# A change to a kernel

A Trainium2 kernel in raw Bass. Each change is traced through the code before it is run; then its result is given, and at the end why.

## The inputs

From the reference program:

~~~python
D_MODEL = 1024
BATCH = 1
SEQ = 1024
DEPTH = 1
N_MEM = 256
D_MIX = D_MODEL
D_A = D_MIX // 4
D_B = D_MIX // 4
D_C = D_MIX // 2
H_A = 4
H_B = 4
H_C = 4
DH_A = D_A // H_A
DH_B = D_B // H_B
DH_C = D_C // H_C
CHUNK = 128
CONV_B = 31
CONV_C = 4
CONV_F = 3
N_XHEADS = 4
DH_X = D_MODEL // N_XHEADS
D_FF = ((8 * D_MODEL // 3 + 255) // 256) * 256
D_IN = 2 * D_A + 2 * D_B + 2 * D_C + 2 * H_C
RMS_EPS = 1e-6
LN_EPS = 1e-5
CHUNK_2 = 64
D_MIX_2 = D_MODEL
SWA_HEAD_DIM = 64
SWA_HEADS = (D_MIX_2 // 2) // SWA_HEAD_DIM
SWA_KV_HEADS = 2
SWA_WIDTH = SWA_HEADS * SWA_HEAD_DIM
SWA_KV_WIDTH = SWA_KV_HEADS * SWA_HEAD_DIM
WINDOW = 128
WINDOW_CHUNKS = WINDOW // CHUNK_2
HGRN_HEAD_DIM = 128
HGRN_WIDTH = D_MIX_2 - SWA_WIDTH
HGRN_HEADS = HGRN_WIDTH // HGRN_HEAD_DIM
IN_SIZES = (SWA_WIDTH, SWA_KV_WIDTH, SWA_KV_WIDTH,
            HGRN_WIDTH, HGRN_WIDTH, HGRN_WIDTH, HGRN_WIDTH)
D_IN_2 = sum(IN_SIZES)
IN_SPLITS = [int(v) for v in np.cumsum(IN_SIZES)[:-1]]
def setup_inputs(seed=0):
    out = dict(first_inputs(seed))
    for name, value in second_inputs(seed + 1).items():
        if name != "x":
            out[name + "_2"] = value
    return out
def setup_inputs(seed=0):
    import zlib
    import numpy as np
    out = dict(_drawn_inputs(seed))
    spreads = {}
    factors = {'b_igate': 42.587,
     'ln_a_g': 8.0,
     'ln_a_b': 8.0,
     'conv_b_b': 2.668,
     'gn_b_g': 5.74,
     'gn_b_b': 4.96,
     'conv_c_b': 2.8,
     'hn_c_g': 5.831,
     'skip_c': 8.0,
     'norm_x_g': 8.0,
     'norm_mem_g': 8.0,
     'norm_ffn_g': 3.353,
     'conv_f_b': 4.245,
     'sinks_2': 64.0,
     'hgrn_lb_2': 6.256}
    for name, (base, spread) in spreads.items():
        noise = np.random.default_rng([zlib.crc32(name.encode()), seed]).standard_normal(out[name].shape)
        drawn = base * np.exp(spread * noise) if base else spread * noise
        out[name] = __import__('jax').numpy.asarray(drawn.astype(out[name].dtype))
    for name, factor in factors.items():
        out[name] = (out[name] * factor).astype(out[name].dtype)
    return out
~~~

## The kernel

This version passes the check below. Parts that the changes do not touch are left out, as marked.

~~~python
from contextlib import ExitStack
import numpy as np
import concourse.bass as bass
from concourse import mybir
F32 = mybir.dt.float32
F32R = mybir.dt.float32r
U32 = mybir.dt.uint32
ACT = mybir.ActivationFunctionType
ALU = mybir.AluOpType
AX = mybir.AxisListType.X
P = 128
T = 1024
D = 1024
KT = D // P
HALF = 512
CH = 128
NCH = T // CH
# ... lines 18 to 20 left out
NH = 4
# ... lines 22 to 29 left out
BLOCK0, PROD0 = {}, {}
# ... lines 31 to 62 left out
        self.eng, self.sem, self.n, self.turn = eng, sem, 0, 0
    def link(self, ins):
        ins.then_inc(self.sem, 1)
        self.n += 1
        self.eng.wait_ge(self.sem, self.turn + self.n)
    def enter(self, i, first, per):
        self.turn, self.start, self.per = (i - first) * per, self.n, per
    def leave(self, trips):
        assert self.n - self.start == self.per, self.n - self.start
        self.n, self.turn = self.start + trips * self.per, 0
def program(nc, ap):
    ctx = ExitStack()
    with ctx:
        semaphores = {}
        def s(name):
            if name not in semaphores:
                semaphores[name] = ctx.enter_context(nc.semaphore(name))
            return semaphores[name]
# ... lines 81 to 101 left out
        act_hi = place("act_hi", [P, KT, T], F32R)
        act_lo = place("act_lo", [P, KT, T], F32R)
# ... lines 104 to 106 left out
        W = place("work", [P, FT, T])
        TMP = place("tmp", [P, 4, T])
        rstd = place("rstd", [P, T])
        cst = place("cst", [P, NKEPT])
        phase = place("phase", [P, 512])
        cols = place("cols", [P, NCOLS])
        small = place("small", [P, 64])
        epsc = place("epsc", [P, 4])
# ... lines 115 to 120 left out
        hi_as_f32 = act_hi[:, :, :].bitcast(F32)
        lo_free = place("lo_free", [P, 4, T], over="act_lo", offset=4 * T)
        hi_free = place("hi_free", [P, 4, T], over="act_hi", offset=4 * T)
        G = ctx.enter_context(nc.psum_tensor("products", [P, 2, T], F32))
        N = ctx.enter_context(nc.psum_tensor("others", [P, 2, T], F32))
# ... lines 126 to 131 left out
        def col(name, k):
            return cols[:, COL[name] + k:COL[name] + k + 1]
        Wc = W[:, :, :].rearrange("p k (c t) -> p k c t", t=CH)
# ... lines 135 to 137 left out
        Tc = TMP[:, :, :].rearrange("p k (c t) -> p k c t", t=CH)
        flat = W[:, :, :].rearrange("p k t -> p (k t)")
        tflat = TMP[:, :, :].rearrange("p k t -> p (k t)")
        sq = [TMP[:, 0, :], TMP[:, 1, :]]
        ssum, root = TMP[:, 2, :], TMP[:, 3, :]
        ident, ones, blk = const("ident"), const("ones"), const("blk")
# ... lines 144 to 147 left out
        heads = lambda v: v.rearrange("p (h t) -> p h t", h=NH)
        xcs, xvs, qT, qw, kT, kw, Wt, Pm = (heads(ml(n)) for n in range(8))
        winter, emm, Et, dn = (heads(ml(8 + n)) for n in range(4))
        vt = ml(12, 2).rearrange("p (h t) -> p h t", h=NH)
        Cst = ml(14, 2).rearrange("p (h t) -> p h t", h=NH)
        sel = phase[:, :].rearrange("p (h t) -> p h t", h=NH)
# ... lines 154 to 157 left out
        Gf = G[:, :, :].rearrange("p a t -> p (a t)")
        Nf = N[:, :, :].rearrange("p a t -> p (a t)")
        Gb = [heads(Gf[:, 512 * n:512 * n + 512]) for n in range(4)]
        Nb = [heads(Nf[:, 512 * n:512 * n + 512]) for n in range(4)]
        z2_tile = [20, 21, 16, 17, 18, 19, 4, 5, 6, 7, 0, 1, 2, 3, 8, 9, 10, 11, 12, 13, 14, 15]
        z2_slots = [G[:, 0, :], G[:, 1, :], N[:, 1, :]] + [G[:, (n + 1) % 2, :] for n in range(3, 22)]
        sw_prob = [TMP[:, 0, :], TMP[:, 1, :]]
        sw_pT = TMP[:, 2, :]
# ... lines 166 to 183 stand in the diff
        std_slots = [N[:, 0, :], N[:, 1, :], G[:, 0, :], G[:, 1, :]]
        mix_jobs = [(ones, 256, [W[:, 10, :], W[:, 11, :]]), (blk, 64, [W[:, 2, :]]), (blk, 64, [W[:, 3, :]])]
        hn_jobs = [(ones, P, [W[:, 4 + n, :]]) for n in range(4)]
        gm_tokens = hi_free[:, 2:4, :].rearrange("p a t -> p (a t)")
        block = ctx.enter_context(nc.Block())
        @block.sync
        def _(sp):
# ... lines 191 to 210 left out
        def _(pool):
# ... lines 212 to 214 left out
            def split(b, turn, slot, low_only=False):
                if low_only:
                    pool.wait_ge(s("kv_high"), low_only(b) + 1)
                else:
                    pool.wait_ge(s(f"weights_loaded{slot}"), 16 * (turn + 1))
# ... lines 220 to 224 left out
                pool.tensor_tensor(w_lo[:, slot, :], w_raw[:, slot, :], w_hi[:, slot, :].bitcast(F32),
                                   ALU.subtract).then_inc(s("weights_split"), 1)
# ... lines 227 to 249 left out
            for k in range(KT):
                pool.wait_ge(s("px_y"), k + 1)
                pool.tensor_tensor(W[:, k, :], W[:, k, :], W[:, 8 + k, :], ALU.add).then_inc(s("px_h"), 1)
            split_blocks(BLOCK0["ffn2"] + 2, NBLOCKS)
            for k in range(1, KT, 2):
                pool.wait_ge(s("pf_y"), k + 1)
                pool.tensor_tensor(W[:, k, :], W[:, k, :], W[:, 8 + k, :], ALU.add).then_inc(s("pf_h_odd"), 1)
        @block.tensor
        def _(pe):
# ... lines 259 to 293 left out
            def gemm(name, n, ready, hi=act_hi, lo=act_lo, width=T, after_two=None, beside=None):
                b, p = BLOCK0[name], PROD0[name]
                peel = 2 + n % 2
                for j in range(peel):
                    project(b + j, p + j, (b + j) % 2, G[:, (p + j) % 2, :], hi, lo, width, ready if j == 0 else None,
                            beside if j == 0 else None)
                    if j == 1 and after_two:
                        after_two()
                with pe.Fori(peel, n, 2) as i:
                    for j in range(2):
                        project(i + (b + j), i + (p + j), (b + peel + j) % 2, G[:, (p + peel + j) % 2, :], hi, lo, width)
# ... lines 305 to 413 left out
            def memory_sums(x):
                def run():
                    pe.wait_ge(s(x + "_mem_sq"), 1)
                    for k in range(KT):
                        last = pe.matmul(N[:, 1, 0:MEM], ones, flat[:, 12 * T + k * MEM:12 * T + (k + 1) * MEM],
                                         start=(k == 0), stop=(k == KT - 1))
                    last.then_inc(s(x + "_mem_sums"), 1)
                return run
            def cross(x):
# ... lines 423 to 425 left out
                def scores(c, slot):
                    pe.wait_ge(s("xa_q_staged"), c + 1 + XA0[x])
                    for h in range(NH):
                        for k in range(2):
                            last = pe.matmul(score_slots[slot][:, MEM * h:MEM * (h + 1)], qs[slot][:, 2 * h + k, :],
                                             keys[:, 2 * h + k, :], start=(k == 0), stop=(k == 1))
                    last.then_inc(s("xa_scores"), 1)
# ... lines 433 to 488 left out
            def total(out, tile):
# ... lines 490 to 492 left out
                last.then_inc(s("fin_totals"), 1)
            def window_scores(u):
                i = u // 4
                pe.wait_ge(s("evacuated"), PROD0["z2"] + 3 + i)
# ... lines 497 to 510 left out
            def window_turn(u):
                pe.wait_ge(s("sw_probs"), u + 1)
                if u:
                    pe.wait_ge(s("sw_out"), u)
# ... lines 515 to 518 left out
                last.then_inc(s("sw_turned"), 1)
            def window_values(u):
# ... lines 521 to 530 left out
                last.then_inc(s("sw_pv"), 1)
            def turn_values():
                pe.wait_ge(s("evacuated"), PROD0["z2"] + 3)
                for c in range(NCH):
                    last = pe.transpose(sw_turn[:, c * CH:(c + 1) * CH], W[:, 21, c * CH:(c + 1) * CH], ident)
                last.then_inc(s("sw_v_turned"), 1)
            def z2():
                b, p = BLOCK0["z2"], PROD0["z2"]
                def beside(n):
                    def run(k):
                        if k == 1 and n == 3:
                            turn_values()
                        if k == 2 and n < 19:
                            window_scores(n - 3)
                        if k == 4 and 4 <= n < 20:
# ... lines 546 to 551 stand in the diff
                    project(b + n, p + n, (b + n) % 2, z2_slots[n], act_hi, act_lo, T, "z2" if n == 0 else None,
                            beside(n) if n >= 3 else None, free=free)
                    if n == 1:
                        pe.wait_ge(s("evacuated"), p)
                        pe.wait_ge(s("fin_sum"), KT)
                        total(N[:, 0, :], fin_sum)
                    if n == 2:
# ... lines 559 to 620 stand in the diff
                                          [(s("cb_done"), 2), (s("evacuated"), PROD0["out1"])]])
            gmlp()
            mlstm()
            pe.wait_ge(s("ml_kept"), NCH + 1)
            standardize("hn", hn_jobs, [[(s("ml_h"), NCH + 1)]] * 4)
            pe.wait_ge(s("std_root"), STD0["hn"][0] + 1)
            gemm("out1", 8, lambda k: (s("y1_lo"), max(4, k + 1)), after_two=memory_sums("1"))
            def attention(x):
                gemm("k" + x, 8, "m" + x, m_hi, m_lo, MEM)
                value_gemm("v" + x)
                gemm("q" + x, 8, "q" + x, after_two=norm_sums("q" + x))
                cross(x)
                pe.wait_ge(s("xa_o_lo"), NCH + 1 + XA0[x])
                gemm("xo" + x, 8, None)
            attention("1")
            ffn("ffn1")
            z2()
# ... lines 638 to 651 stand in the diff
            ffn("ffn2")
            norm_sums("pf")()
        @block.scalar
        def _(act):
            chain = Chain(act, s("act_chain"))
            def apart():
                act.wait_ge(s("consts"), 32)
            def squares(name, src, ready, before_last=None):
                for k in range(KT):
# ... lines 661 to 665 left out
                    act.activation(sq[k % 2], src(k), ACT.Square).then_inc(s("squares"), 1)
            def roots(name):
                act.wait_ge(*norm("token_sums", name, 1, 1))
                chain.link(act.activation(root, N[:, 0, :], ACT.Ln, bias=epsc[:, 0:1], scale=1.0 / D))
                act.activation(rstd[:, :], root, ACT.Exp, scale=-0.5).then_inc(s("roots"), 1)
            def weights_high(x, n):
# ... lines 672 to 674 left out
                act.activation(w_hi[:, b % 2, :], w_raw[:, b % 2, :], ACT.Copy).then_inc(s("kv_high"), 1)
            def split_high(name, src, gain, ready=None, beside=None):
                for k in range(KT):
# ... lines 678 to 681 left out
                    act.activation(act_hi[:, k, :], src(k), ACT.Identity, scale=col(gain, k)).then_inc(s("operand_hi"), 1)
            def standardize(name, jobs):
                job0, done = STD0[name]
                for t in range(sum(len(tiles) for _, _, tiles in jobs)):
                    act.wait_ge(s("std_centred"), done + t + 1)
                    tile = [tile for _, _, tiles in jobs for tile in tiles][t]
                    act.activation(hi_free[:, t, :], tile, ACT.Square).then_inc(s("std_sq"), 1)
# ... lines 689 to 691 left out
                for n in range(len(jobs)):
                    act.activation(lo_free[:, n, :], lo_free[:, n, :], ACT.Exp, scale=-0.5).then_inc(s("std_root"), 1)
# ... lines 694 to 707 left out
            for k in range(KT):
                act.wait_ge(s(f"x_in{k}"), 16)
                act.activation(act_hi[:, k, :], W[:, k, :], ACT.Identity, scale=col("mix1", k)).then_inc(s("operand_hi"), 1)
                if k >= 2:
                    act.wait_ge(*norm("squares_summed", "z1", k - 1))
                act.activation(sq[k % 2], W[:, k, :], ACT.Square).then_inc(s("squares"), 1)
# ... lines 714 to 719 left out
            act.activation(rowE[0:NH, :], rowE[0:NH, :], ACT.Ln, bias=1.0).then_inc(s("row_log"), 1)
            for n in range(2):
                act.wait_ge(s("evacuated"), E0 + 4 + n)
# ... lines 723 to 726 left out
            for n in range(4):
                act.wait_ge(s("evacuated"), E0 + 10 + n)
# ... lines 729 to 794 left out
            def cross(x):
# ... lines 796 to 808 left out
                def chunk(c, slot, ahead=3):
                    act.wait_ge(s("xa_turned"), c + 1 + XA0[x])
                    act.activation(pT, N[:, 1, :], ACT.Copy).then_inc(s("xa_pT"), 1)
# ... lines 812 to 819 left out
                act.wait_ge(s("evacuated"), PROD0["xo" + x])
# ... lines 821 to 829 left out
            def ffn(name, two_tile_function):
                def hidden(c):
# ... lines 832 to 840 left out
                    for j in range(2):
                        act.wait_ge(s("ff_hidden"), 2 * c + j + 1 + FF0[name])
                        act.activation(g_hi[:, j, :], W[:, 16 + j, :], ACT.Copy).then_inc(s("ff_g_hi"), 1)
# ... lines 844 to 864 left out
            for k in range(KT):
                act.wait_ge(s("evacuated"), PROD0["z2"] - KT + k + 1)
                act.activation(act_hi[:, k, :], W[:, k, :], ACT.Identity, scale=fold[:, k:k + 1]).then_inc(s("operand_hi"), 1)
                act.activation(fin_sq(k), W[:, k, :], ACT.Square).then_inc(s("fin_squares"), 1)
                load(ap["parked"][:, k, :], W[:, k, :], "parked")
            load(phase[:, :], ap["consts"][:, CST["hg_reset"]:CST["hg_reset"] + 512], "phase2_in")
            def window_exponentials(u):
                o = 20 * (u % 2)
                act.wait_ge(s("sw_negmax"), u + 1)
                for n in range(4):
                    act.activation(sw_prob[u % 2][:, n * 256:(n + 1) * 256], sw_prob[u % 2][:, n * 256:(n + 1) * 256], ACT.Exp,
                                   bias=small[:, o + 8 + n:o + 9 + n], accum_out=small[:, o + 12 + n:o + 13 + n])
                act.activation(small[:, o + 16:o + 20], small[:, o + 4:o + 8], ACT.Exp).then_inc(s("sw_exps"), 1)
            def turned_probs(u):
                act.wait_ge(s("sw_turned"), u + 1)
                if u:
                    act.wait_ge(s("sw_pv"), u)
                act.activation(sw_pT, sw_turn, ACT.Copy).then_inc(s("sw_pT"), 1)
            def window_out(u):
                act.wait_ge(s("sw_pv"), u + 1)
                at = slice((u % 4) * 256, (u % 4) * 256 + 256)
# ... lines 886 to 892 stand in the diff
            chain.link(act.activation(fin_root, N[:, 0, :], ACT.Ln, bias=epsc[:, 2:3], scale=1.0 / D))
            act.activation(z2_scale, fin_root, ACT.Exp, scale=-0.5).then_inc(s("fin_roots"), 1)
            act.wait_ge(s("lb_diff"), 1)
            act.activation(small[:, 48:52], small[:, 48:52], ACT.Exp).then_inc(s("lb_exp"), 1)
            act.wait_ge(s("fin_totals"), 2)
            act.wait_ge(s("fin_roots"), 1)
            chain.link(act.activation(fin_root, N[:, 0, :], ACT.Ln, bias=epsc[:, 0:1], scale=1.0 / D))
            act.activation(fin_root, fin_root, ACT.Exp, scale=-0.5).then_inc(s("fin_roots"), 1)
            act.wait_ge(s("fin_roots"), 2)
            load(parked_scale, fin_root, "scale_out")
# ... lines 903 to 970 stand in the diff
            def post(name, nxt, gain, src_done, before_last=None, beside=None):
                squares(name, y_tile, src_done, before_last)
                roots(name)
                for k in range(KT):
                    if beside:
                        beside(k)
                    act.wait_ge(s(name + "_h"), k + 1)
                    act.activation(act_hi[:, k, :], W[:, k, :], ACT.Identity, scale=col(gain, k)).then_inc(s("operand_hi"), 1)
                    if k >= 2:
                        act.wait_ge(*norm("squares_summed", nxt, k - 1))
                    act.activation(sq[k % 2], W[:, k, :], ACT.Square).then_inc(s("squares"), 1)
# ... lines 982 to 1001 left out
        def _(dve):
            chain = Chain(dve, s("dve_chain"))
# ... lines 1004 to 1009 left out
            def sums(name, k):
                dve.wait_ge(*norm("squares", name, k + 1))
                if k:
                    dve.wait_ge(*norm("squares_summed", name, k))
                    dve.tensor_tensor(ssum, ssum, sq[k % 2], ALU.add).then_inc(s("squares_summed"), 1)
# ... lines 1015 to 1018 left out
            def split_low(name, k, src, gain):
                dve.wait_ge(*operand_count("operand_hi", name, k + 1))
                dve.scalar_tensor_tensor(act_lo[:, k, :], src(k), col(gain, k), hi_as_f32[:, k, :], ALU.mult,
                                         ALU.subtract).then_inc(s("operand_lo"), 1)
            def low(name, k, tile, hi_count):
                dve.wait_ge(s(name + "_hi"), hi_count)
                dve.tensor_tensor(act_lo[:, k, :], tile, hi_as_f32[:, k, :], ALU.subtract).then_inc(s(name + "_lo"), 1)
# ... lines 1026 to 1045 left out
            dve.memset(epsc[:, 0:1], RMS_EPS).then_inc(s("eps"), 1)
            dve.memset(epsc[:, 1:2], LN_EPS).then_inc(s("eps"), 1)
# ... lines 1048 to 1272 left out
                        dve.tensor_tensor(TMP[:, j, :], ff_slots[j], rstd[:, :], ALU.mult).then_inc(s("evacuated"), 1)
# ... lines 1274 to 1300 left out
                        dve.tensor_tensor(target(o), target(o), ff_slots[o % 4], ALU.add).then_inc(s("evacuated"), 1)
# ... lines 1302 to 1314 left out
                    dve.tensor_tensor(target(o), target(o), ff_slots[o % 4], ALU.add).then_inc(s("evacuated"), 1)
# ... lines 1316 to 1357 left out
            def z2_low(k):
                dve.wait_ge(*operand_count("operand_hi", "z2", k + 1))
                dve.scalar_tensor_tensor(act_lo[:, k, :], W[:, k, :], fold[:, k:k + 1], hi_as_f32[:, k, :], ALU.mult,
                                         ALU.subtract).then_inc(s("operand_lo"), 1)
            dve.wait_ge(s("fold"), 4)
            for o in range(KT):
                dve.wait_ge(s("product_quarters"), 4 * (BLOCK0["z2"] - 2) + o + 1)
                dve.tensor_tensor(W[:, o, :], W[:, o, :], ff_slots[o % 4], ALU.add).then_inc(s("evacuated"), 1)
# ... lines 1366 to 1376 left out
            for k in range(1, KT):
                if k > 1:
                    dve.wait_ge(s("fin_sum1"), k - 1)
                dve.tensor_tensor(fin_sq(0), fin_sq(0), fin_sq(k), ALU.add).then_inc(s("fin_sum1"), 1)
# ... lines 1381 to 1387 left out
            def window_largest(u):
# ... lines 1389 to 1392 left out
                if u >= 2:
                    dve.wait_ge(s("sw_turned"), u - 1)
# ... lines 1395 to 1400 left out
                link(dve.scalar_tensor_tensor(split3(pr), split3(sw_score), 0.125,
                                              mask.rearrange("p (a m) -> p a m", a=1).to_broadcast(shape), ALU.mult, ALU.min))
                link(dve.tensor_reduce(of(0), pr.rearrange("p (j m) -> p j m", m=256), AX, ALU.max))
                link(dve.tensor_tensor(of(0), of(0), sinks, ALU.max))
                link(dve.tensor_tensor(of(4), sinks, of(0), ALU.subtract))
                dve.tensor_scalar(of(8), of(0), -1.0, None, ALU.mult).then_inc(s("sw_negmax"), 1)
            def window_probs(u):
                o = 20 * (u % 2)
                of = lambda n: small[:, o + n:o + n + 4]
                dve.wait_ge(s("sw_exps"), u + 1)
                link(dve.tensor_tensor(of(12), of(12), of(16), ALU.add))
                link(dve.reciprocal(of(12), of(12)))
                pr = sw_prob[u % 2].rearrange("p (j m) -> p j m", m=256)
                dve.tensor_tensor(pr, pr, of(12).rearrange("p (j m) -> p j m", m=1).to_broadcast([P, 4, 256]), ALU.mult)\
                   .then_inc(s("sw_probs"), 1)
            def z2_out(n):
# ... lines 1417 to 1428 stand in the diff
                z2_out(n)
            for n in range(3, 19):
# ... lines 1431 to 1463 stand in the diff
                q_, f_, o = Wc[:, 0:4, c, :], Wc[:, 4:8, c, :], c % 2
                dve.wait_ge(s("hg_exp"), 4 * c + 3)
                dve.scalar_tensor_tensor(hg_K2[o], f_, 1.0, hg_K2[o], ALU.subtract, ALU.mult, reverse0=True).then_inc(s("hg_k2"), 1)
                dve.scalar_tensor_tensor(hg_Q1[o], q_, qscale, hg_Q1[o], ALU.mult, ALU.mult).then_inc(s("hg_qk"), 1)
                dve.scalar_tensor_tensor(hg_K1[o], f_, 1.0, hg_K1[o], ALU.subtract, ALU.mult, reverse0=True).then_inc(s("hg_qk"), 1)
                dve.wait_ge(s("hg_exp"), 4 * c + 4)
                link(dve.tensor_copy(hg_decay(c), parts(hg_Q2[o])[:, :, 63:64]))
                dve.scalar_tensor_tensor(hg_Q2[o], q_, qscale, hg_Q2[o], ALU.mult, ALU.mult).then_inc(s("hg_qk"), 1)
            def masked(c):
                dve.wait_ge(s("hg_scores"), c + 1)
# ... lines 1474 to 1525 stand in the diff
            def post(name, nxt, post_gain, gain, loaded=None, beside=None):
                have_rstd(name)
                for k in range(KT):
                    if loaded:
                        dve.wait_ge(*loaded(k))
                    link(dve.scalar_tensor_tensor(root, W[:, 8 + k, :], col(post_gain, k), rstd[:, :], ALU.mult, ALU.mult))
                    dve.tensor_tensor(W[:, k, :], W[:, k, :], root, ALU.add).then_inc(s(name + "_h"), 1)
# ... lines 1533 to 1541 left out
            to_tiles("out2", "pm", y_tile, False, None, lambda: memory("2"), residual)
# ... lines 1543 to 1563 left out
            for k in range(KT):
                normalised("pf", k, "post_ffn")
                if k % 2 == 0:
                    dve.wait_ge(s("pf_y"), k + 1)
                    dve.tensor_tensor(W[:, k, :], W[:, k, :], W[:, 8 + k, :], ALU.add).then_inc(s("pf_h"), 1)
# ... lines 1569 to 1657 left out
~~~

## The check

Each version is built for the chip and then run in the instruction-level simulator with its race detector on. The run must end, and the outputs must be finite and agree with the reference within bounds. A version can fail by a data race, a semaphore race, a deadlock, NaN or inf, wrong values, a read of memory that it has not written, or a refusal by the build. The simulator fills memory that was never written with NaN and refuses most reads of bytes that still belong to an earlier tile.

## Change 1, to the kernel above

~~~diff
--- before.py
+++ after.py
@@ -166,18 +166,25 @@
         sw_score, sw_turn = N[:, 0, :], N[:, 1, :]
         def unit_chunks(u):
             return (1, 0) if u % 4 == 0 else (2 * (u % 4), 2 * (u % 4) + 1)
-        hh = hi_free.rearrange("p k t -> p (k t)")
+        z2_dst = lambda n: TMP[:, (3, 0, 1, 2)[n - 18], :] if n >= 18 else W[:, z2_tile[n], :]
+        hh = lo_free.rearrange("p k t -> p (k t)")
         late = W[:, 20:22, :].rearrange("p k t -> p (k t)")
         pair_of = lambda v, n: [heads(v[:, 512 * (n + o):512 * (n + o) + 512]) for o in range(2)]
-        hg_Q1, hg_K1, hg_K2, hg_Q2 = (pair_of(hh, 2 * n) for n in range(4))
+        hg_Q1, hg_K1, hg_K2, hg_Q2 = ([heads(late[:, 512 * n:512 * n + 512]), heads(hh[:, 512 * n:512 * n + 512])] for n in range(4))
         hg_vtok, hg_k2tok = pair_of(rstd[:, :], 0)
-        hg_D1, hg_S = pair_of(late, 0)
-        hg_AT = heads(late[:, 1024:1536])
-        hg_squared = lo_free.rearrange("p k (c t) -> p k c t", t=CH)
-        hg_out = [Gb[3], Nb[0]]
-        hg_b = lambda c: heads(tflat[:, 512 * c:512 * c + 512])
-        hg_b_of = lambda h: tflat.rearrange("p (c h t) -> p c h t", h=NH, t=CH)[:, :, h, :]
+        hg_D1, hg_S = pair_of(hh, 4)
+        hg_AT = heads(hh[:, 3072:3584])
+        hg_cums = W[:, 12:16, :].rearrange("p k t -> p (k t)")
+        hg_b = lambda c: heads(hg_cums[:, 512 * c:512 * c + 512])
+        hg_b_of = lambda h: hg_cums.rearrange("p (c h t) -> p c h t", h=NH, t=CH)[:, :, h, :]
+        hg_sums = hg_cums
+        hg_sum = lambda c: hg_sums[:, 512 * c:512 * c + 512]
+        hg_gate = lambda c, h: TMP[:, (3, 0, 1, 2)[h], c * CH:(c + 1) * CH]
+        hg_turn_v, hg_turn_k, hg_score, hg_out = Nb[0], Nb[1], Nb[2], [Nb[3], Gb[0]]
+        hg_new = [Gb[2], Gb[3]]
+        hg_norm = Gf[:, 512:1024]
         hg_decay = lambda c: small[:, 8 * (c % 3):8 * (c % 3) + 8].rearrange("p (h t) -> p h t", t=1)
+        hg_batches = [(0, 4), (4, 6), (6, 8)]
         parked_scale = nc.dram_tensor("parked_scale", (P, T), F32, kind="Internal").ap()
         fin_sq = lambda k: W[:, 8 + k, :]
         z2_scale, fin_sum, fin_root = rstd[:, :], TMP[:, 3, :], TMP[:, 3, :]
@@ -546,6 +553,9 @@
                             window_turn(n - 4)
                         if k == 6 and 4 <= n < 20:
                             window_values(n - 4)
+                        if k == 4 and n == 21:
+                            hgrn_turn(0)
+                            hgrn_scores(0)
                     return run
                 for n in range(22):
                     free = p - 3 + n if n < 3 else p + n - 2 if n < 5 else p + n - 1
@@ -559,62 +569,69 @@
                         pe.wait_ge(s("fin_roots"), 1)
                         pe.wait_ge(s("fin_sum1"), KT - 1)
                         total(N[:, 0, :], fin_sq(0))
+            def hgrn_turn(c):
+                pe.wait_ge(s("hg_k2"), c + 1)
+                if c:
+                    pe.wait_ge(s("hg_tokens"), 2 * c)
+                else:
+                    pe.wait_ge(s("sw_out"), 16)
+                for h in range(NH):
+                    pe.transpose(hg_turn_v[:, h, :], Wc[:, 8 + h, c, :], ident)
+                for h in range(NH):
+                    last = pe.transpose(hg_turn_k[:, h, :], hg_K2[c % 2][:, h, :], ident)
+                last.then_inc(s("hg_turned"), 1)
+            def hgrn_scores(c):
+                pe.wait_ge(s("hg_qk"), 3 * c + 2)
+                if c:
+                    pe.wait_ge(s("hg_masked"), c)
+                for h in range(NH):
+                    last = pe.matmul(hg_score[:, h, :], hg_K1[c % 2][:, h, :], hg_Q1[c % 2][:, h, :], start=True, stop=True)
+                last.then_inc(s("hg_scores"), 1)
             def mixer2():
-                pe.wait_ge(s("evacuated"), PROD0["out2"])
-                pe.wait_ge(s("hg_init"), 2)
-                def turn(c):
-                    pe.wait_ge(s("hg_k2"), c + 1)
-                    if c:
-                        pe.wait_ge(s("hg_tokens"), 2 * c)
-                    for h in range(NH):
-                        pe.transpose(Gb[1][:, h, :], Wc[:, 8 + h, c, :], ident)
-                    for h in range(NH):
-                        last = pe.transpose(Gb[2][:, h, :], hg_K2[c % 2][:, h, :], ident)
-                    last.then_inc(s("hg_turned"), 1)
-                def scores(c):
-                    pe.wait_ge(s("hg_qk"), 3 * c + 2)
-                    if c:
-                        pe.wait_ge(s("hg_masked"), c)
-                    for h in range(NH):
-                        last = pe.matmul(Gb[0][:, h, :], hg_K1[c % 2][:, h, :], hg_Q1[c % 2][:, h, :], start=True, stop=True)
-                    last.then_inc(s("hg_scores"), 1)
-                def intra(c):
-                    pe.wait_ge(s("hg_masked"), c + 1)
+                def updates(c):
                     pe.wait_ge(s("hg_tokens"), 2 * c + 2)
-                    if c >= 2:
-                        pe.wait_ge(s("hg_gated"), c - 1)
-                        pe.wait_ge(s("hg_squares"), c - 1)
-                    for h in range(NH):
-                        last = pe.matmul(hg_out[c % 2][:, h, :], hg_vtok[:, h, :], hg_AT[:, h, :], start=(h == 0), stop=False,
-                                         skip_group_check=True)
-                    last.then_inc(s("hg_intra"), 1)
-                def updates(c):
                     if c:
                         pe.wait_ge(s("hg_S"), 2 * c)
                     for h in range(NH):
                         for sub in range(2 if c + 1 < NCH else 1):
                             r = slice(64 * sub, 64 * sub + 64)
-                            last = pe.matmul(Nb[2 + sub][:, h, :], hg_k2tok[r, h, :], hg_vtok[r, h, :], start=True, stop=True)
+                            last = pe.matmul(hg_new[sub][:, h, :], hg_k2tok[r, h, :], hg_vtok[r, h, :], start=True, stop=True)
                     last.then_inc(s("hg_update"), 1)
                 def inter(c, sub):
                     pe.wait_ge(s("hg_qk"), 3 * c + 3)
-                    if c or sub:
-                        pe.wait_ge(s("hg_S"), 2 * c + sub)
+                    pe.wait_ge(s("hg_S"), 2 * c + sub)
                     r = slice(64 * sub, 64 * sub + 64)
                     for h in range(NH):
-                        last = pe.matmul(hg_out[c % 2][:, h, r], hg_S[:, h, :], hg_Q2[c % 2][:, h, r], start=False,
-                                         stop=(sub == 1 and h == 3), skip_group_check=True)
+                        last = pe.matmul(hg_out[c % 2][:, h, r], hg_S[:, h, :], hg_Q2[c % 2][:, h, r],
+                                         start=(sub == 0 and h == 0), stop=(sub == 1 and h == 3), skip_group_check=True)
                     last.then_inc(s("hg_inter"), 1)
-                turn(0)
-                scores(0)
+                def intra(c):
+                    pe.wait_ge(s("hg_masked"), c + 1)
+                    pe.wait_ge(s("hg_tokens"), 2 * c + 2)
+                    for h in range(NH):
+                        last = pe.matmul(hg_out[c % 2][:, h, :], hg_vtok[:, h, :], hg_AT[:, h, :], start=(c == 0 and h == 0),
+                                         stop=False, skip_group_check=True)
+                    last.then_inc(s("hg_intra"), 1)
+                def square_sums(c):
+                    pe.wait_ge(s("hg_squares"), c + 1)
+                    if c:
+                        pe.wait_ge(s("hg_summed"), c)
+                    pe.matmul(hg_norm, ones, hg_sum(c), start=True, stop=True).then_inc(s("hr_sums"), 1)
+                pe.wait_ge(s("evacuated"), PROD0["out2"])
                 for c in range(NCH):
+                    if c:
+                        if c >= 2:
+                            pe.wait_ge(s("hg_gated"), c - 1)
+                        inter(c, 0)
+                    updates(c)
                     intra(c)
-                    updates(c)
-                    inter(c, 0)
+                    inter(c, 1)
                     if c + 1 < NCH:
-                        turn(c + 1)
-                        scores(c + 1)
-                    inter(c, 1)
+                        hgrn_turn(c + 1)
+                        hgrn_scores(c + 1)
+                    if c:
+                        square_sums(c - 1)
+                square_sums(NCH - 1)
             pe.wait_ge(s("consts"), 32)
             gemm("z1", 17, "z1", beside=lambda k: square_sum("z1", k))
             standardize("mix", mix_jobs, [[(s("gelus"), 4)], [(s("cb_done"), 1)],
@@ -638,14 +655,8 @@
             mixer2()
             pe.wait_ge(s("sw_o_lo"), 4)
             pe.wait_ge(s("hg_gated"), NCH)
-            pe.wait_ge(s("hg_squares"), NCH)
-            for n in range(4):
-                for h in range(2):
-                    c = slice(h * HALF, (h + 1) * HALF)
-                    last = pe.matmul(std_slots[n][:, c], ones, lo_free[:, n, c], start=True, stop=True)
-                last.then_inc(s("hr_sums"), 1)
-            pe.wait_ge(s("hr_root"), 1)
-            gemm("out2", 8, lambda k: (s("y2_lo"), max(1, k - 3)), after_two=memory_sums("2"))
+            gemm("out2", 8, lambda k: (s("y2_lo"), max(0, k - 3) * len(hg_batches)) if k > 3 else (s("sw_o_lo"), 4),
+                 after_two=memory_sums("2"))
             norm_sums("pm")()
             attention("2")
             norm_sums("px")()
@@ -886,7 +897,7 @@
                 act.activation(W[:, 16 + u // 4, at], sw_turn[:, 0:256], ACT.Copy).then_inc(s("sw_out"), 1)
             def z2_function(n):
                 if n >= 0 and z2_tile[n] // 4 in (0, 1, 3):
-                    tile = W[:, z2_tile[n], :]
+                    tile = z2_dst(n)
                     act.wait_ge(s("evacuated"), PROD0["z2"] + n + 1)
                     act.activation(tile, tile, ACT.Sigmoid if z2_tile[n] // 4 == 1 else ACT.Silu).then_inc(s("z2_act"), 1)
             act.wait_ge(s("fin_totals"), 1)
@@ -903,68 +914,93 @@
             act.wait_ge(s("sw_v_turned"), 1)
             act.activation(W[:, 21, :], sw_turn, ACT.Copy).then_inc(s("sw_v"), 1)
             window_exponentials(0)
+            def logs(h):
+                act.wait_ge(s("hg_f"), h + 1)
+                act.activation(hg_b_of(h), W[:, 4 + h, :].rearrange("p (c t) -> p c t", t=CH), ACT.Ln).then_inc(s("hg_log"), 1)
             for n in range(4, 20):
                 z2_function(n - 1 if n > 6 else -1)
+                if n == 12:
+                    act.wait_ge(s("fin_totals"), 2)
+                    for h in range(NH):
+                        logs(h)
                 turned_probs(n - 4)
                 if n < 19:
                     window_exponentials(n - 3)
                 window_out(n - 4)
             z2_function(19)
-            act.wait_ge(s("hg_f"), 4)
-            act.wait_ge(s("scale_out"), 16)
-            for h in range(NH):
-                act.activation(hg_b_of(h), W[:, 4 + h, :].rearrange("p (c t) -> p c t", t=CH), ACT.Ln).then_inc(s("hg_log"), 1)
-            z2_function(20)
-            z2_function(21)
-            act.wait_ge(s("evacuated"), PROD0["out2"])
             def exponentials(c):
                 act.wait_ge(s("hg_d"), 2 * c + 1)
                 if c >= 2:
                     act.wait_ge(s("hg_scores"), c - 1)
-                act.activation(hg_Q1[c % 2], hg_D1, ACT.Exp).then_inc(s("hg_exp"), 1)
-                act.activation(hg_K1[c % 2], hg_D1, ACT.Exp, scale=-1.0).then_inc(s("hg_exp"), 1)
+                act.activation(hg_K1[c % 2], hg_D1 if c else hg_Q1[0], ACT.Exp, scale=-1.0).then_inc(s("hg_exp"), 1)
+                act.activation(hg_Q1[c % 2], hg_D1 if c else hg_Q1[0], ACT.Exp).then_inc(s("hg_exp"), 1)
                 act.wait_ge(s("hg_d"), 2 * c + 2)
                 act.activation(hg_K2[c % 2], hg_K2[c % 2], ACT.Exp).then_inc(s("hg_exp"), 1)
                 if c >= 2:
-                    act.wait_ge(s("hg_inter"), 2 * c - 2)
+                    act.wait_ge(s("hg_inter"), 2 * c - 3)
                 act.activation(hg_Q2[c % 2], hg_b(c), ACT.Exp).then_inc(s("hg_exp"), 1)
             def tokens(c):
                 act.wait_ge(s("hg_turned"), c + 1)
                 if c:
                     act.wait_ge(s("hg_update"), c)
-                act.activation(hg_vtok, Gb[1], ACT.Copy).then_inc(s("hg_tokens"), 1)
-                act.activation(hg_k2tok, Gb[2], ACT.Copy).then_inc(s("hg_tokens"), 1)
+                    act.wait_ge(s("hg_intra"), c)
+                else:
+                    act.wait_ge(s("evacuated"), PROD0["out2"])
+                act.activation(hg_vtok, hg_turn_v, ACT.Copy).then_inc(s("hg_tokens"), 1)
+                act.activation(hg_k2tok, hg_turn_k, ACT.Copy).then_inc(s("hg_tokens"), 1)
             def squared(c):
-                act.wait_ge(s("hg_inter"), 2 * c + 2)
-                act.activation(hg_squared[:, :, c, :], hg_out[c % 2], ACT.Square).then_inc(s("hg_squares"), 1)
+                act.wait_ge(s("hg_inter"), 2 * c + 1)
+                act.activation(heads(hg_sum(c)), hg_out[c % 2], ACT.Square).then_inc(s("hg_squares"), 1)
+            def summed(c):
+                act.wait_ge(s("hr_sums"), c + 1)
+                act.activation(hg_sum(c), hg_norm, ACT.Copy).then_inc(s("hg_summed"), 1)
+            def head_roots(n):
+                a, b = hg_batches[n]
+                act.wait_ge(s("hg_summed"), b)
+                part = hg_sums[:, 512 * a:512 * b]
+                chain.link(act.activation(part, part, ACT.Ln, bias=epsc[:, 0:1], scale=1.0 / P))
+                act.activation(part, part, ACT.Exp, scale=-0.5).then_inc(s("hr_root"), 1)
+            def recurrent_high(n):
+                a, b = hg_batches[n]
+                t = slice(a * CH, b * CH)
+                act.wait_ge(s("hr_y"), b)
+                for h in range(NH):
+                    act.activation(act_hi[:, 4 + h, t], W[:, h, t], ACT.Copy).then_inc(s("y2_hi"), 1)
             def attention_high(n):
                 act.activation(act_hi[:, n, :], W[:, 16 + n, :], ACT.Copy).then_inc(s("sw_o_hi"), 1)
             exponentials(0)
+            z2_function(20)
+            z2_function(21)
+            act.wait_ge(s("evacuated"), PROD0["out2"])
+            tokens(0)
             exponentials(1)
-            tokens(0)
             for c in range(NCH):
                 if c:
                     squared(c - 1)
                 if c + 1 < NCH:
                     tokens(c + 1)
-                if c % 2 == 0:
-                    attention_high(c // 2)
                 if c + 2 < NCH:
                     exponentials(c + 2)
+                if c >= 2:
+                    summed(c - 2)
+                if 1 <= c <= 4:
+                    attention_high(c - 1)
+                if c == 5:
+                    head_roots(0)
+                if c == 7:
+                    head_roots(1)
+                    recurrent_high(0)
             squared(NCH - 1)
+            summed(NCH - 2)
+            summed(NCH - 1)
+            head_roots(2)
+            act.wait_ge(s("sw_o_hi"), 4)
+            act.wait_ge(s("hg_inter"), 2 * NCH - 1)
+            act.wait_ge(s("hg_S"), 2 * NCH - 1)
             load(W[:, 20:22, :], ap["memT2"], "2_mem_in")
-            for n in range(4):
-                act.wait_ge(s("hr_sums"), n + 1)
-                chain.link(act.activation(W[:, 16 + n, :], std_slots[n], ACT.Ln, bias=epsc[:, 0:1], scale=1.0 / P))
-            def hgrn_root(n):
-                act.activation(W[:, 16 + n, :], W[:, 16 + n, :], ACT.Exp, scale=-0.5).then_inc(s("hr_root"), 1)
-            hgrn_root(0)
-            for n in range(4):
-                if n < 3:
-                    hgrn_root(n + 1)
-                act.wait_ge(s("hr_y"), n + 1)
-                act.activation(act_hi[:, 4 + n, :], W[:, n, :], ACT.Copy).then_inc(s("y2_hi"), 1)
-            act.wait_ge(s("y2_lo"), 4)
+            recurrent_high(1)
+            recurrent_high(2)
+            act.wait_ge(s("y2_lo"), 4 * len(hg_batches))
             load(rstd[:, :], parked_scale, "scale_in")
             for k in range(KT):
                 load(W[:, k, :], ap["parked"][:, k, :], f"x_in{k}")
@@ -1417,12 +1453,17 @@
                 product("z2", n)
                 if z2_tile[n] == 0:
                     dve.wait_ge(s("parked"), 16 * KT)
-                dve.tensor_tensor(W[:, z2_tile[n], :], z2_slots[n], z2_scale, ALU.mult).then_inc(s("evacuated"), 1)
+                dve.tensor_tensor(z2_dst(n), z2_slots[n], z2_scale, ALU.mult).then_inc(s("evacuated"), 1)
             def forget(n):
                 h = z2_tile[n] - 4
                 dve.wait_ge(s("z2_act"), h + 1)
                 dve.tensor_scalar(W[:, 4 + h, :], W[:, 4 + h, :], small[:, 52 + h:53 + h], small[:, 48 + h:49 + h],
                                   ALU.mult, ALU.add).then_inc(s("hg_f"), 1)
+            def cumulated(c):
+                dve.wait_ge(s("hg_log"), NH)
+                dve.wait_ge(s("phase2_in"), 16)
+                part = hg_cums[:, 512 * c:512 * c + 512]
+                dve.tensor_tensor_scan(part, phase[:, :], part, 0.0, ALU.mult, ALU.add).then_inc(s("hg_b"), 1)
             dve.wait_ge(s("fin_roots"), 1)
             dve.wait_ge(s("parked"), 16 * KT)
             for n in range(3):
@@ -1431,33 +1472,28 @@
                 window_largest(n - 3)
                 if 4 <= z2_tile[n - 1] < 8:
                     forget(n - 1)
+                if n in (13, 14, 15, 16):
+                    cumulated(2 * (n - 13))
+                    cumulated(2 * (n - 13) + 1)
                 window_probs(n - 3)
+                if n == 18:
+                    dve.wait_ge(s("scale_out"), 16)
                 z2_out(n)
+            dve.wait_ge(s("sw_turned"), 15)
             z2_out(19)
-            z2_out(20)
-            dve.wait_ge(s("hg_log"), NH)
-            dve.wait_ge(s("phase2_in"), 16)
-            for c in range(NCH):
-                part = tflat[:, 512 * c:512 * c + 512]
-                dve.tensor_tensor_scan(part, phase[:, :], part, 0.0, ALU.mult, ALU.add).then_inc(s("hg_b"), 1)
-            z2_out(21)
+            dve.wait_ge(s("sw_pv"), 16)
             qscale = float(P) ** -0.5
-            dve.wait_ge(s("evacuated"), PROD0["out2"])
-            dve.wait_ge(s("sw_out"), 16)
-            dve.memset(hg_AT, 0.0).then_inc(s("hg_init"), 1)
-            dve.memset(hg_S, 0.0).then_inc(s("hg_init"), 1)
-            dve.wait_ge(s("hg_init"), 2)
-            dve.wait_ge(s("hg_b"), 8)
-            dve.wait_ge(s("phase2_in"), 16)
             hmask = const("hg_mask").bitcast(U32).rearrange("p (a t) -> p a t", a=1).to_broadcast([P, NH, P])
             parts = lambda v: v.rearrange("p h (a t) -> p (h a) t", t=64)
             def decays(c):
-                if c:
+                if c == 0:
+                    dve.wait_ge(s("hg_b"), 8)
+                if c >= 2:
                     dve.wait_ge(s("hg_exp"), 4 * c - 2)
-                if c >= 2:
                     dve.wait_ge(s("hg_turned"), c - 1)
                 b_ = parts(hg_b(c))
-                dve.tensor_tensor(parts(hg_D1), b_, b_[:, :, 31:32].to_broadcast([P, 8, 64]), ALU.subtract).then_inc(s("hg_d"), 1)
+                dve.tensor_tensor(parts(hg_D1 if c else hg_Q1[0]), b_, b_[:, :, 31:32].to_broadcast([P, 8, 64]), ALU.subtract)\
+                   .then_inc(s("hg_d"), 1)
                 dve.tensor_tensor(parts(hg_K2[c % 2]), b_[:, :, 63:64].to_broadcast([P, 8, 64]), b_, ALU.subtract)\
                    .then_inc(s("hg_d"), 1)
             def weighted(c):
@@ -1474,52 +1510,74 @@
                 if c:
                     dve.wait_ge(s("hg_intra"), c)
                 dve.memset(small[:, 60:61], 0.0)
-                dve.copy_predicated(hg_AT, hmask, Gb[0]).then_inc(s("hg_masked"), 1)
+                dve.copy_predicated(hg_AT, hmask, hg_score).then_inc(s("hg_masked"), 1)
             def state(c, sub):
                 dve.wait_ge(s("hg_update"), c + 1)
-                dve.wait_ge(s("hg_inter"), 2 * c + sub + 1)
                 if c or sub:
+                    dve.wait_ge(s("hg_inter"), 2 * c + sub)
                     dve.wait_ge(s("hg_S"), 2 * c + sub)
+                if c == 0 and sub == 0:
+                    dve.tensor_copy(hg_S, hg_new[0]).then_inc(s("hg_S"), 1)
+                    return
                 for h in range(NH):
                     last = dve.scalar_tensor_tensor(hg_S[:, h, :], hg_S[:, h, :], hg_decay(c)[:, 2 * h + sub, :],
-                                                    Nb[2 + sub][:, h, :], ALU.mult, ALU.add)
+                                                    hg_new[sub][:, h, :], ALU.mult, ALU.add)
                 last.then_inc(s("hg_S"), 1)
             def gated(c):
                 dve.wait_ge(s("hg_squares"), c + 1)
-                dve.wait_ge(s("z2_act"), 12)
-                dve.scalar_tensor_tensor(Wc[:, 0:4, c, :], hg_out[c % 2], col("onorm", 0), Wc[:, 12:16, c, :], ALU.mult, ALU.mult)\
-                   .then_inc(s("hg_gated"), 1)
+                if c == 0:
+                    dve.wait_ge(s("z2_act"), 12)
+                for a, b in ((0, 1), (1, 4)):
+                    last = dve.scalar_tensor_tensor(Wc[:, a:b, c, :], hg_out[c % 2][:, a:b, :], col("onorm", 0),
+                                                    Tc[:, (a + 3) % 4:(a + 3) % 4 + b - a, c, :], ALU.mult, ALU.mult)
+                last.then_inc(s("hg_gated"), 1)
+            def normed(n):
+                a, b = hg_batches[n]
+                dve.wait_ge(s("hr_root"), n + 1)
+                dve.wait_ge(s("hg_gated"), b)
+                for c in range(a, b):
+                    dve.tensor_tensor(Wc[:, 0:4, c, :], Wc[:, 0:4, c, :], heads(hg_sum(c)), ALU.mult).then_inc(s("hr_y"), 1)
+            def recurrent_low(n):
+                a, b = hg_batches[n]
+                t = slice(a * CH, b * CH)
+                for h in range(NH):
+                    dve.wait_ge(s("y2_hi"), NH * n + h + 1)
+                    dve.tensor_tensor(act_lo[:, 4 + h, t], W[:, h, t], hi_as_f32[:, 4 + h, t], ALU.subtract).then_inc(s("y2_lo"), 1)
             def attention_low(n):
                 dve.wait_ge(s("sw_o_hi"), n + 1)
                 dve.tensor_tensor(act_lo[:, n, :], W[:, 16 + n, :], hi_as_f32[:, n, :], ALU.subtract).then_inc(s("sw_o_lo"), 1)
             decays(0)
+            z2_out(20)
+            weighted(0)
+            z2_out(21)
+            dve.memset(hg_AT, 0.0).then_inc(s("hg_init"), 1)
+            dve.wait_ge(s("hg_init"), 1)
+            masked(0)
             decays(1)
-            weighted(0)
-            weighted(1)
-            masked(0)
             for c in range(NCH):
                 state(c, 0)
+                if c == 0:
+                    weighted(1)
+                if c + 2 < NCH:
+                    decays(c + 2)
+                if c + 1 < NCH:
+                    state(c, 1)
+                if c:
+                    gated(c - 1)
                 if c + 1 < NCH:
                     masked(c + 1)
                 if c + 2 < NCH:
-                    decays(c + 2)
-                if c:
-                    gated(c - 1)
-                if c + 1 < NCH:
-                    state(c, 1)
-                if c % 2:
-                    attention_low(c // 2)
-                if c + 2 < NCH:
                     weighted(c + 2)
+                if 2 <= c <= 5:
+                    attention_low(c - 2)
+                if c == 6:
+                    normed(0)
             gated(NCH - 1)
-            dve.wait_ge(s("hg_gated"), NCH)
-            for n in range(4):
-                dve.wait_ge(s("hr_root"), n + 1)
-                dve.tensor_tensor(W[:, n, :], W[:, n, :], W[:, 16 + n, :], ALU.mult).then_inc(s("hr_y"), 1)
-                if n:
-                    low("y2", 3 + n, W[:, n - 1, :], n)
-            dve.wait_ge(s("hr_y"), 4)
-            low("y2", 7, W[:, 3, :], 4)
+            normed(1)
+            recurrent_low(0)
+            normed(2)
+            recurrent_low(1)
+            recurrent_low(2)
             def normalised(name, k, gain):
                 dve.scalar_tensor_tensor(W[:, 8 + k, :], W[:, 8 + k, :], col(gain, k), rstd[:, :], ALU.mult, ALU.mult)\
                    .then_inc(s(name + "_y"), 1)
~~~

### Trace

1. The hunks in order.
 - Views: the recurrent buffers move. Chunk-even Q1/K1/K2/Q2 go to `late` (W 20-21), and chunk-odd ones to `lo_free` (act_lo tiles 4-7) with D1, S and AT. Cumulated logs and squares share W 12-15, and gates move to TMP 3,0,1,2. PSUM: turns in Nb[0], Nb[1]; scores in Nb[2]; outputs in Nb[3], Gb[0]; norm in Gb[1]; updates in Gb[2], Gb[3].
 - PE in `z2`: `hgrn_turn(0)` and `hgrn_scores(0)` run inside projection 21.
 - PE `mixer2`: inter(0,0) is dropped, start flags move, and per-chunk `square_sums` is added.
 - PE before out2: waits on `hr_root` and `hg_squares` go, and the ready function changes to multiples of `len(hg_batches)`=3.
 - ACT: logs move to n=12, with new `summed`, `head_roots` and `recurrent_high`.
 - DVE: scans move to n=13-16, with new `normed` and `recurrent_low`; `state(0,0)` becomes a copy.

2. Early writes to W 12-15. `fin_sq(4..7)` lie there. `logs` follows `act.wait_ge(s("fin_totals"), 2)`, and PE's second total follows `fin_sum1` at KT-1=7, so every DVE read has ended. `forget` runs at DVE n=7..10 and gives hg_f 4 before ACT n=12. The scans wait `hg_log` 4 at n=13. Closed.

3. Gates into TMP. n=18 goes to TMP 3 after `scale_out` 16. n=19 goes to TMP 0 after `sw_turned` 15, which is unit 14, the last user of `sw_prob[0]`. n=20 and 21 go to TMP 1 and 2 after `sw_pv` 16. `gated` reads head 0 from TMP 3 and heads 1-3 from TMP 0-2, matching `z2_dst`. Closed.

4. Does chunk 0 trample operands while z2 still multiplies? Its buffers are in `late`, written after `sw_pv` 16. AT is cleared after `z2_out(21)`, whose product is complete, and decays(1) comes later still. Turn(0) needs `hg_k2` 1, which comes from weighted(0), placed before z2_out(21). Weighted(0) needs z2_out(20), a product PE has already issued. No cycle. Turn(0) also waits `sw_out` 16 before touching N. Closed.

5. Counts. `hg_inter`: inter(0,1)=1, inter(c,0)=2c, inter(c,1)=2c+1. `squared(c)` waits 2c+1, exponentials(c) waits 2c-3=inter(c-2,1), and state(c,sub) waits 2c+sub. `hg_S`: state(c,0)=2c+1, state(c,1)=2c+2, last 15, matching 2*NCH-1. decays(2) waits hg_exp 6, both readers of D1 for chunk 1. All agree.

6. Written bits. For c=0, intra h=0 starts. For c>=1, inter(c,0) h=0 starts and clears the bank. Intra then adds in columns 0:64 of each head and overwrites 64:128, as "PSUM — Partial Sum Buffer" in the Trainium skill describes bit by bit. Inter(c,1) adds. The values are right.

7. Middle trip c=2. PE: gated 1, qk 9, S 4, tokens 6, masked 3, S 5, turn(3) with k2 4 from weighted(3) in DVE trip 1, then square_sums(1) with summed 1. ACT: squared(1), tokens(3), exponentials(4), summed(0). DVE trip 2 gives decays(4), state(2,1), gated(1), masked(3). All progress. At c=7, recurrent_high(0) needs `hr_y` 4 from normed(0) in DVE trip 6. At the tail, head_roots(2) needs summed 8 and hr_sums 8, both reachable. No deadlock.

8. Overlay of act_lo tiles 4-7. recurrent_low(0) writes over Q1[1], K2[1], D1 and AT. gated(7) waits `hg_squares` 8, and thus hg_inter 15, so all those readers are done. The memT2 load waits for inter 15. Closed.

9. out2's operands. `recurrent_low` runs batch by batch: batch 0 raises `y2_lo` to 1,2,3,4 for tiles 4,5,6,7 at tokens 0:512. Batch 1 makes 5..8 for tokens 512:768. Batch 2 makes 9..12 for 768:1024. Tile 4 is whole only at 9, tile 5 at 10, tile 6 at 11, tile 7 at 12.
 The new ready function is `max(0, k - 3) * len(hg_batches)`: k=4 waits 3, k=5 waits 6, k=6 waits 9, k=7 waits 12. At k=4 only the first 512 tokens of three tiles are promised. The count would fit increments made tile by tile, but the code makes them batch by batch.

10. Does another wait cover it? PE has `sw_o_lo` 4 and `hg_gated` 8. `normed(2)` comes after gated(7) and after recurrent_low(0), and recurrent_low(1) follows that. So tile 4's tokens 512:1024 in act_lo have no order with a k=4 matmul over width T. The act_hi part 768:1024, written by ACT recurrent_high(2) after hr_y 8, has none either. The removed wait `hr_root` 1 gave nothing here.
 The body of `project` is left out. If it finished tokens 0:512 for all k before touching 512:1024, the k=7 wait of 12 would cover the second half; batch 0 is exactly the first half. If it takes both halves at each k, the race stands. The printed per-k waits and `beside(k)` calls fit either.

11. PSUM into out2. `hg_norm` is Gb[1], in G[:,0]. The last ACT read is summed(7), after hr_sums 8. PE then goes to out2 with no wait on `hg_summed` 8, since `hg_gated` 8 depends on squared(7) only. out2's first product writes `G[:, (p + j) % 2, :]`. With an even PROD0["out2"] it overwrites Gb[1] beside that read; with an odd one the write comes after the y2_lo 12 wait, which is downstream of head_roots(2). The parity is in left-out lines, so this is a second possible race.

12. Weighing. The recurrence, flags and slot reuse close. The wait of 3 at k=4 against a tile complete at 9 is the strongest fault; it is unordered access to act_lo and act_hi, escaping only by a half-outer `project`. The hg_norm overwrite is possible besides. The forecast is a data race at the start of out2.

Verdict before the run: it fails with a data race (chance of passing: 32 in 100).

### Result

The version failed with a data race.

~~~text
RaceCondition: Single-core race (core 0)
READ(act_hi_49) without proper synchronization with prior op WRITE(act_hi_49) which is Activation instruction #579, but this READ is only synchronized with Activation instructions through #574.
Prior Instruction I-7341 : ACT Activation wait:S[hr_y]>=6 out=[dt.float32r@act_hi_49_set+4608:[[8192, 128], [1, 256]]] in=[dt.float32@work_54_set+512:[[22528, 128], [1, 256]], 0, 1, 0] func=ActivationFunctionType.Copy  update:S[y2_hi]++1
Current Instruction I-4651 :  PE Matmult out=[dt.float32@products_set+1536:[[2048, 128], [1, 512]]] in=[dt.float32r@act_hi_49_set+4608:[[8192, 128], [1, 512]], dt.float32r@w_hi_52_set+1536:[[2048, 128], [1, 128]]] start_tensor_calc=False stop_tensor_calc=False tile_size=(128, 128) tile_position=(0, 0) 
~~~

## Trying a fix

Step 9 found this. The read at act_hi 4608 is tile 4, tokens 512:1024; ACT #579, behind hr_y 6, is recurrent_high(1) writing tokens 512:768. A wait of 3 on y2_lo precedes it. Tile k needs all three batches, hence 9, 10, 11 and 12 for k = 4 to 7.

~~~diff
--- before.py
+++ after.py
@@ -656,5 +656,5 @@
             pe.wait_ge(s("sw_o_lo"), 4)
             pe.wait_ge(s("hg_gated"), NCH)
-            gemm("out2", 8, lambda k: (s("y2_lo"), max(0, k - 3) * len(hg_batches)) if k > 3 else (s("sw_o_lo"), 4),
+            gemm("out2", 8, lambda k: (s("y2_lo"), NH * (len(hg_batches) - 1) + k - 3) if k > 3 else (s("sw_o_lo"), 4),
                  after_two=memory_sums("2"))
             norm_sums("pm")()
~~~

The last batch raises y2_lo to 9 through 12, one tile each, and every such increment follows the matching y2_hi, so both operands are whole. The increments come from DVE alone and need nothing from out2, so no cycle appears. The message's output lies in G[:, 1, :], so the first product likely spares hg_norm in G[:, 0, :], and the second follows count 12. A later hidden overlap, in the memory or reload stage, remains the main risk. Chance of passing: 80 in 100.

The patched version passed the check.

The pass confirms that waits of 9 to 12 order both operands, and that no later fault in the memory or reload stage stops the check; the patched version was not run on a chip. The patch cures the fault. It gives up only the early starts on unfinished tiles: PE may still begin tile 4 before the last parts of tiles 5 to 7. That the first product spares `hg_norm` was marked only as likely, because the parity of `PROD0["out2"]` is in left-out lines; the message settles it, as shown below.

## Why change 1 failed

The code sets the rule: a count must be read in the order of its increments. Before the change each `low("y2", ...)` finished a whole tile, so a wait for `max(1, k - 3)` named a complete operand. A chip could be harmed (not run). The Trainium skill's "Trainium Architecture — The Big Picture" says that engines meet only through semaphores, so PE could multiply old bytes of `act_hi`, and of `act_lo` too.

The trace in hindsight. The forecast was right. Step 9 decided it, by setting 3, 6, 9, 12 against the batch order.

Step 10 rested on the left-out body of `project`. The message settles its doubt: the second half is read at k = 4, before the wait for 12. That step listed `act_hi` 768:1024 and did not list 512:768, the part reported.

Step 11's doubt about `hg_norm` turned on a left-out parity. The reported product writes `products` at 1536, which is `G[:, 1, 512:1024]`. It must be the first product, since the second follows the wait for 12. out2 therefore writes `G[:, 0, :]` only after `hg_summed` 8, and the second suspicion falls, in the patched version as well.

To carry over. When a producer is changed from whole tiles to batches of tokens across several tiles, list which tile and tokens each increment covers, and check that each consumer's wait reaches the last increment of every range it reads.
